# A change to a kernel

A Trainium2 kernel in raw Bass. Each change is traced through the code before it is run; then its result is given, and at the end why.

## The inputs

From the reference program:

~~~python
D_MODEL = 1024
BATCH = 1
SEQ = 512
DEPTH = 2
N_MIXERS = 2
N_HYENA = (DEPTH + 1) // 2
N_RWKV = DEPTH // 2
RMS_EPS = 1e-6
HY_ORDER = 2
HY_N_PROJ = HY_ORDER + 1
HY_SHORT_CONV = 3
HY_EMB = 33
HY_BANDS = (HY_EMB - 1) // 2
HY_FILTER_WIDTH = 64
HY_DECAY_TARGET = 1e-2
HY_FAST_DECAY_PCT = 0.3
HY_SLOW_DECAY_PCT = 1.5
RW_HEAD = 64
RW_HEADS = D_MODEL // RW_HEAD
RW_DECAY_LORA = 64
RW_ICLR_LORA = 64
RW_VRES_LORA = 32
RW_GATE_LORA = 128
RW_GN_EPS = RW_HEAD * 1e-5
RW_N_LERP = 6
D_FF = ((8 * D_MODEL // 3 + 255) // 256) * 256
FFN_CONV = 3
_first_inputs = first_inputs
_narrow_inputs = first_inputs
DEPTH_2 = 1
MLA_HEADS = 4
QK_NOPE_DIM = 64
QK_ROPE_DIM = 32
V_HEAD_DIM = 64
Q_RANK = D_MODEL // 4
KV_RANK = D_MODEL // 8
ROPE_BASE = 10000.0
Q_BLOCK = 128
SG_GROUPS = 4
SG_WIDTH = D_MODEL // 4
SG_CHUNK = 128
CONV_WIDTH = D_MODEL // 4
CONV_K = 3
POOL_WINDOWS = (2, 4, 8, 16)
POOL_WIDTH = D_MODEL // 4
POOL_GROUP = POOL_WIDTH // 4
N_BRANCH = 4
EPS = 1e-6
N_MOD = 6
def setup_inputs(seed=0):
    out = dict(first_inputs(seed))
    for name, value in second_inputs(seed + 1).items():
        if name != "x":
            out[name + "_2"] = value
    for name, value in third_inputs(seed + 2).items():
        if name != "x":
            out[name + "_3"] = value
    return out
def setup_inputs(seed=0):
    import zlib
    import numpy as np
    out = dict(_drawn_inputs(seed))
    spreads = {}
    factors = {'gate_b_2': 3.44,
     'b_dw_3': 5.614,
     'g_conv_ln_3': 3.853,
     'b_conv_ln_3': 3.636,
     'g_out_attn_3': 3.644,
     'g_out_conv_3': 3.742,
     'g_norm2_3': 2.696}
    for name, (base, spread) in spreads.items():
        noise = np.random.default_rng([zlib.crc32(name.encode()), seed]).standard_normal(out[name].shape)
        drawn = base * np.exp(spread * noise) if base else spread * noise
        out[name] = jnp.asarray(drawn.astype(out[name].dtype))
    for name, factor in factors.items():
        out[name] = (out[name] * factor).astype(out[name].dtype)
    return out
~~~

## The kernel

This version passes the check below. Parts that the changes do not touch are left out, as marked.

~~~python
from contextlib import ExitStack, nullcontext
import numpy as np
import concourse.bass as bass
from concourse import mybir
F32 = mybir.dt.float32
F32R = mybir.dt.float32r
I32 = mybir.dt.int32
ACT = mybir.ActivationFunctionType
ALU = mybir.AluOpType
AX = mybir.AxisListType
P = 128
S = 512
D = 1024
DT = D // P
# ... lines 15 to 17 left out
RING = 4
AHEAD = 3
SLAB = 1024
BANKS = 4
# ... lines 22 to 61 left out
STREAM = [
    ("hy_in", 24, 1, 24), ("hy_kdft", 0, 0, 2), ("hy_udft", 0, 0, 2), ("hy_idft", 8, 0, 2), ("hy_out", 8, 1, 8),
    ("up0", 2 * F1T, 1, 2 * F1T), ("down0", 8, 3, 24),
    ("rw_lora1", 4, 1, 3), ("rw_r", 8, 1, 8), ("rw_k", 8, 1, 8), ("rw_v", 8, 1, 8), ("rw_a2", 8, 0, 1),
# ... lines 66 to 78 stand in the diff
        self.name, self.tiles, self.per_tile, self.slabs = name, tiles, per_tile, slabs
        self.slab0, self.tile0, self.shared0 = slab0, tile0, shared0
        self.split0 = self.run_end = None
STAGE = {}
NSLAB = _tile = _shared = 0
for _name, _n, _s, _all in STREAM:
    STAGE[_name] = Stage(_name, _n, _s, _all, NSLAB, _tile, _shared)
# ... lines 86 to 89 left out
for _run in SPLIT:
    for _name in _run:
        STAGE[_name].split0, STAGE[_name].run_end = _split, STAGE[_run[-1]].slab0 + STAGE[_run[-1]].slabs
# ... lines 93 to 96 left out
    def go(self, ins):
        ins.then_inc(self.sem, 1)
        self.n += 1
# ... lines 100 to 108 left out
    def tell(self, *sems):
        self.settle()
        for s in sems:
            self.eng.sem_inc(s, 1)
# ... lines 113 to 117 left out
class Tile:
    def __init__(self, st, j, it, body):
        self.st, self.j, self.it, self.body = st, j, it, body
        self.idx = j if it is None else it * body + j
        self.bank = (st.tile0 + j) % BANKS
    def ready(self):
        v = self.st.slab0 + (self.j + 1) * self.st.per_tile
        return v if self.it is None else self.it * (self.body * self.st.per_tile) + v
    def bank_uses(self):
        v = (self.st.tile0 + self.j) // BANKS
        return v if self.it is None else self.it * (self.body // BANKS) + v
def loop_tiles(eng, st, steps=None, body=8):
    full = st.tiles // body if st.per_tile and st.tiles >= 2 * body else 0
    peel = st.tiles - full * body if full else 0
    for j in range(peel):
        yield Tile(st, j, None, body)
    if full:
        if steps:
            steps.restart()
        with eng.Fori(0, full) as it:
            for j in range(peel, peel + body):
                yield Tile(st, j, it, body)
            if steps:
                steps.restart()
    else:
        for j in range(st.tiles):
            yield Tile(st, j, None, body)
def build(nc, d, out):
    ctx = ExitStack()
    with ctx:
# ... lines 148 to 154 left out
        with nc.sbuf_tensor("w_high", [P, RING, SLAB], F32R) as w_high:
            pass
        scratch = sb("scratch", [P, RING, SLAB])
        def in_arena(*tensors):
            with ExitStack() as place:
                return [place.enter_context(nc.sbuf_tensor(n, [P, tiles, S], F32R)) for n, tiles in tensors]
        _, hyH_high = in_arena(("gap8", 40), ("hyena_high", DT))
        ffG_high, ffG_low, _, ffH = in_arena(("ffn1_high", F1T), ("ffn1_low", F1T), ("gap1", 4), ("ffn1_h", 2 * DT))
        _, f_high, f_low, fH = in_arena(("gap2", 16), ("ffn2_high", F2T // 2), ("ffn2_low", F2T // 2),
                                        ("ffn2_h", 2 * DT))
        _, mixB_high, mixA_low, mixB_low, _, mixA_high = in_arena(
            ("gap5", 24), ("mix_b_high", DT), ("mix_a_low", DT), ("mix_b_low", DT), ("gap6", DT), ("mix_a_high", DT))
# ... lines 167 to 172 stand in the diff
            a(nc.scalar.activation(masks[:, 0, P:2 * P + 64], const("causal", 0, P + 64), ACT.Copy))
        arena = sb("arena", [P, NT, S])
        with nc.sbuf_tensor("w_low", [P, RING, SLAB], F32R) as w_low:
            pass
        ring = sb("ring", [P, RING, SLAB])
        X = sb("X", [P, DT, S])
        with nc.sbuf_tensor("h_low", [P, DT, S], F32R) as h_low:
            pass
        H = sb("H", [P, DT, S])
# ... lines 182 to 184 left out
        gp = ctx.enter_context(nc.psum_tensor("gp", [P, BANKS, S], F32))
        aux = ctx.enter_context(nc.psum_tensor("aux", [P, BANKS, S], F32))
        def pcol(name, i=0):
            return par[:, bass.ds(POFF[name] + i, 1)]
# ... lines 189 to 193 left out
        slab_done = sem("slab_done")
        shared_done = sem("shared_done")
        drained = [sem(f"drained{i}") for i in range(BANKS)]
        x_ready = sem("x_ready")
        h_ready = sem("h_ready")
# ... lines 199 to 206 left out
        def slab_wait(pe, slab, it=None, per_it=0):
            v = 16 * (slab // RING + 1)
            pe.wait_ge(landed[slab % RING], v if it is None else it * (16 * per_it // RING) + v)
        def bank_wait(pe, t):
            if t.it is not None or t.st.tile0 + t.j >= BANKS:
                pe.wait_ge(drained[t.bank], t.bank_uses())
        def stream_pe(pe, name, rhs, ksizes=None, width=P, before=None, body=8):
            st = STAGE[name]
            kt = ksizes or [DT] * st.per_tile
            for t in loop_tiles(pe, st, None, body):
                if before:
                    before(t)
                bank_wait(pe, t)
                k = 0
                for s, n in enumerate(kt):
                    slab = st.slab0 + t.j * st.per_tile + s
                    slab_wait(pe, slab, t.it, t.body * st.per_tile)
                    for i in range(n):
                        last = nc.tensor.matmul(gp[0:width, t.bank, :], ring[:, slab % RING, i * P:i * P + width],
                                                rhs(k, t), start=(k == 0), stop=(k == sum(kt) - 1))
                        k += 1
                    last.then_inc(slab_done, 1)
        high_ready, low_ready = sem("high_ready"), sem("low_ready")
        def split_act(act, slab, st, it=None, per_it=0):
            v = 16 * (slab // RING + 1)
            act.wait_ge(landed[slab % RING], v if it is None else it * (16 * per_it // RING) + v)
            nc.scalar.activation(w_high[:, slab % RING, :], ring[:, slab % RING, :], ACT.Copy).then_inc(high_ready, 1)
        def split_first_act(act, name, lo=0, hi=AHEAD):
            st = STAGE[name]
            for s in range(lo, hi):
                split_act(act, st.slab0 + s, st)
        def split_ahead_act(act, t):
            st, per = t.st, t.st.per_tile
            for s in range(per):
                slab = st.slab0 + t.j * per + s
                if t.it is None and slab + AHEAD >= st.run_end:
                    continue
                split_act(act, slab + AHEAD, st, t.it, t.body * per)
# ... lines 245 to 247 left out
        def split_pool(pool, g, run, lo=0, hi=None):
            st = STAGE[run[0]]
            n = (sum(STAGE[name].slabs for name in run) if hi is None else hi) - lo
            slab0, split0, body = st.slab0 + lo, st.split0 + lo, 8
            def low(slab, count):
                pool.wait_ge(high_ready, count)
                nc.gpsimd.tensor_tensor(w_low[:, slab % RING, :], ring[:, slab % RING, :], w_high[:, slab % RING, :],
                                        ALU.subtract).then_inc(low_ready, 1)
            if n >= body:
                with pool.Fori(0, n // body) as it:
                    for j in range(body):
                        low(slab0 + j, it * body + (split0 + j + 1))
            for j in range(n // body * body, n):
                low(slab0 + j, split0 + j + 1)
        def split_pe(pe, name, high, low, ksizes=None, before=None, body=8, beside=None, between=None, opening=0):
            st = STAGE[name]
            kt = ksizes or [DT] * st.per_tile
            def low_wait(t, s):
                j = t.j * st.per_tile + s
                pe.wait_ge(low_ready, st.split0 + j + 1 if t.it is None else
                           t.it * (t.body * st.per_tile) + (st.split0 + j + 1))
            def passes(t, s, i, k):
                if between:
                    between(t.j, k)
                slab, w = st.slab0 + t.j * st.per_tile + s, slice(i * P, (i + 1) * P)
# ... lines 273 to 276 left out
            def opened(tiles):
                for k in range(DT):
                    before(k)
                    for t in tiles:
# ... lines 281 to 284 left out
                        if k == DT - 1:
                            last.then_inc(slab_done, 1)
            if opening:
                opened([Tile(st, j, None, body) for j in range(opening)])
            for t in loop_tiles(pe, st, None, body):
# ... lines 290 to 295 left out
                for s, n in enumerate(kt):
# ... lines 297 to 302 left out
                    last.then_inc(slab_done, 1)
        def tiles_of(tensor, base=0):
            return lambda k: tensor[:, base + k, :]
        h_made, h_high = sem("dft_ready"), sem("spec_read")
        def high_act(act, a, high, shift=None, keep=False):
            for k in range(DT):
# ... lines 309 to 313 left out
                if bias is None or keep:
                    nc.scalar.activation(high(k), H[:, k, :], ACT.Copy).then_inc(h_high, 1)
                else:
                    nc.scalar.activation(high(k), H[:, k, :], ACT.Identity, bias=bias).then_inc(h_high, 1)
        def split_h_dve(dve, v, high, low, make, shift=None):
            def lower(k):
                dve.wait_ge(h_high, n_dve.high + k + 1)
                if shift is None:
                    nc.vector.tensor_tensor(low(k), H[:, k, :], high(k).bitcast(F32), ALU.subtract).then_inc(h_ready, 1)
                else:
                    nc.vector.scalar_tensor_tensor(out=low(k), in0=H[:, k, :], scalar=pcol("b_ada3", shift * DT + k),
                                                   in1=high(k).bitcast(F32), op0=ALU.add,
                                                   op1=ALU.subtract).then_inc(h_ready, 1)
# ... lines 327 to 342 left out
        def split_gain_dve(k, gain, g0, high, low):
            nc.vector.scalar_tensor_tensor(out=low(k), in0=X[:, k, :], scalar=pcol(gain, g0 + k),
                                           in1=high(k).bitcast(F32), op0=ALU.mult, op1=ALU.subtract).then_inc(h_ready, 1)
        def residual_gain_act(act, a, name, gain, g0, high, sq):
            base = n_act.x - DT
            def made(k):
# ... lines 349 to 357 left out
        def residual_gain_dve(dve, v, name, bias, gain, g0, high, low, sq):
            def made(k):
# ... lines 360 to 363 left out
            for t in loop_tiles(dve, STAGE[name], v):
                consume_wait(dve, t)
# ... lines 366 to 369 left out
                v.tell(drained[t.bank], x_ready)
# ... lines 371 to 376 left out
        def inverse_root(act, a, scale, eps, bank=0, into=None):
# ... lines 378 to 389 left out
        def h_parts_before(pe):
            n_pe.h += DT
            base = n_pe.h - DT
            return lambda k: pe.wait_ge(h_ready, base + k + 1)
        def split_tile_dve(dve, v, src, high, low, done):
            v(nc.vector.tensor_copy(high, src))
            v.go(nc.vector.tensor_tensor(low, src, high, ALU.subtract))
            v.tell(done)
        def consume_wait(eng, t):
            st = t.st
            if st.per_tile:
                eng.wait_ge(slab_done, t.ready())
            elif t.j < st.tiles - 1:
                eng.wait_ge(shared_done, st.shared0 + t.j + 1)
            else:
                eng.wait_ge(slab_done, st.slab0 + st.slabs)
        def shared_tile_done(t, last):
            if t.j < t.st.tiles - 1:
                last.then_inc(shared_done, 1)
# ... lines 409 to 419 left out
        def norm_act(act, a, n, src, sq, src_wait, scale, eps="eps", root_wait=None, first=None):
# ... lines 421 to 465 left out
        n_pe, n_act, n_dve = Count(), Count(), Count()
# ... lines 467 to 477 left out
        def pre_norm_act(act, a, first=None):
# ... lines 479 to 486 left out
        def h_before(pe):
            n_pe.h += DT
            need = n_pe.h
            def before(t):
# ... lines 491 to 560 left out
        def hyena_pe(pe):
# ... lines 562 to 596 left out
            split_pe(pe, "hy_in", tiles_of(hyH_high), tiles_of(h_low), before=split_x, body=24, beside=beside)
# ... lines 598 to 652 left out
            split_pe(pe, "hy_out", tiles_of(hyH_high), tiles_of(h_low),
                     before=lambda k: pe.wait_ge(hy_ready, k + 1))
        def hyena_act(act, a):
            act.wait_ge(par_in, 16)
            first = STAGE["hy_in"]
# ... lines 658 to 667 left out
            for t in loop_tiles(act, STAGE["hy_in"], a, body=24):
# ... lines 669 to 708 left out
            residual_gain_act(act, a, "hy_out", "norm_ffn", 0, tiles_of(ffH), arena_tiles(0))
# ... lines 710 to 726 left out
        def hyena_dve(dve, v):
# ... lines 728 to 759 left out
            for t in loop_tiles(dve, STAGE["hy_in"], v, body=24):
# ... lines 761 to 805 left out
            for t in loop_tiles(dve, STAGE["hy_idft"]):
                consume_wait(dve, t)
                u, skip, ps = arena[:, hU + t.j, :], pcol("hy_skip", t.j), gp[:, t.bank, :]
                first, back = u[:, 0:256], u[:, 511:255:-1]
# ... lines 810 to 820 left out
            residual_gain_dve(dve, v, "hy_out", lambda i: pcol("hy_b_out", i), "norm_ffn", 0, tiles_of(ffH),
                              tiles_of(ffH, DT), arena_tiles(0))
# ... lines 823 to 826 left out
        def ffn1_pe(pe, layer):
            def beside(j):
                if j == 1:
                    folded_norm_pe(pe, arena_tiles(ffSQ[layer]), False)
            split_pe(pe, f"up{layer}", tiles_of(ffH), tiles_of(ffH, DT), before=h_parts_before(pe), beside=beside)
            split_pe(pe, f"down{layer}", tiles_of(ffG_high), tiles_of(ffG_low), ksizes=[8, 8, 6],
                     before=lambda k: pe.wait_ge(pair_done, layer * F1T + 2 + k + 1))
# ... lines 834 to 841 left out
        ADA_GROUP = 4
# ... lines 843 to 847 left out
        def ada_dve(dve, v, i, it=None):
# ... lines 849 to 853 left out
            if i % ADA_GROUP == ADA_GROUP - 1:
                first = i - (ADA_GROUP - 1)
# ... lines 856 to 870 left out
        def gated(layer, t, pair):
            n = 2 * (layer * F1T + pair)
            return n if t.it is None else t.it * 8 + n
# ... lines 874 to 1308 left out
            split_pe(pe, "rw_o", tiles_of(hyH_high), tiles_of(ffG_high), before=lambda k: pe.wait_ge(yg_ready, k + 1))
        def rwkv_act(act, a):
            root_norm_act(act, a)
            tiles = list(loop_tiles(act, STAGE["rw_lora1"]))
# ... lines 1313 to 1317 left out
            def high(i):
# ... lines 1319 to 1336 left out
            copy_act(act, a, "rw_r", arena_tiles(wR), done=rkv_ready)
# ... lines 1338 to 1340 left out
            copy_act(act, a, "rw_k", arena_tiles(wK), done=rkv_ready)
            for t in loop_tiles(act, STAGE["rw_v"], a):
# ... lines 1343 to 1423 left out
            residual_gain_act(act, a, "rw_o", "norm_ffn", DT, tiles_of(ffH), arena_tiles(ffSQ[1]))
        def rwkv_pool(pool, g):
# ... lines 1426 to 1429 left out
            def slab(s):
# ... lines 1431 to 1484 left out
        def rwkv_dve(dve, v):
# ... lines 1486 to 1559 left out
            def add(it, lv):
                for d in DIRS:
                    dve.wait_ge(rw_dX, n_lv(it, lv - 1, d))
                    x = side(XS[d], lv, d)
                    nc.vector.tensor_tensor(x, x, side(MIDDLE[d], lv, d), ALU.subtract).then_inc(rw_XS, 1)
# ... lines 1565 to 1675 left out
            def gate(t):
# ... lines 1677 to 1701 left out
            before = []
# ... lines 1703 to 1716 left out
            residual_gain_dve(dve, v, "rw_o", None, "norm_ffn", DT, tiles_of(ffH), tiles_of(ffH, DT),
                              arena_tiles(ffSQ[1]))
# ... lines 1719 to 1726 left out
        def final_gain_act(act, a):
            base = n_act.x - DT
            def made(k):
# ... lines 1730 to 1734 left out
            for t in loop_tiles(act, STAGE["down1"], a):
# ... lines 1736 to 1741 left out
        def final_gain_dve(dve, v, beside):
            def made(k):
# ... lines 1744 to 1748 left out
            for t in loop_tiles(dve, STAGE["down1"], v):
                consume_wait(dve, t)
                x = X[:, t.j, :]
                v.go(nc.vector.tensor_tensor(x, gp[:, t.bank, :], x, ALU.add))
                v.tell(drained[t.bank], x_ready)
# ... lines 1754 to 1791 left out
        def in2_scale(dve, v, t):
            consume_wait(dve, t)
# ... lines 1794 to 1820 left out
        at_score, at_max, at_exp, at_norm, at_tr, at_pt, at_pv = (
# ... lines 1822 to 1830 left out
        def attention_pe(pe, A, beside=None):
# ... lines 1832 to 1841 left out
            def values(i):
# ... lines 1843 to 1847 left out
                last.then_inc(at_pv, 1)
# ... lines 1849 to 1869 left out
        def attention_act(act, A, beside=None):
            def copy(i):
                u, n = A.units[i], A.u0 + i
                act.wait_ge(at_tr, n + 1)
                if n >= 2:
                    act.wait_ge(at_pv, n - 1)
                nc.scalar.activation(A.pt(n)[:, 0:u.nk], gp[:, 3, 0:u.nk], ACT.Copy).then_inc(at_pt, 1)
            def exp(i):
                u, n = A.units[i], A.u0 + i
                act.wait_ge(at_max, n + 1)
                if n >= 2:
                    act.wait_ge(at_tr, n - 1)
                nc.scalar.activation(A.p(n)[:, 0:u.nk], gp[:, n % A.banks, 0:u.nk], ACT.Exp, bias=stat(n, 1),
                                     scale=A.scale if u.root is None else u.root,
                                     accum_out=stat(n, 2)).then_inc(at_exp, 1)
            exp(0)
            for i in range(len(A.units)):
                if i + 1 < len(A.units):
                    exp(i + 1)
                copy(i)
                if beside:
                    beside(i)
        def attention_dve(dve, v, A, beside=None):
            def maximum(i):
                u, n = A.units[i], A.u0 + i
                dve.wait_ge(at_score, n + 1)
                v(nc.vector.tensor_reduce(stat(n, 0), gp[:, n % A.banks, 0:u.nk], AX.X, ALU.max))
                if u.root is None:
                    nc.vector.tensor_scalar(stat(n, 1), stat(n, 0), -A.scale, None, ALU.mult).then_inc(at_max, 1)
                else:
                    nc.vector.tensor_scalar(stat(n, 1), stat(n, 0), u.root, -1.0, ALU.mult, ALU.mult).then_inc(at_max, 1)
            maximum(0)
            maximum(1)
            for i, u in enumerate(A.units):
                n = A.u0 + i
                dve.wait_ge(at_exp, n + 1)
                v(nc.vector.reciprocal(stat(n, 3), stat(n, 2)))
                p = A.p(n)[:, 0:u.nk]
                nc.vector.tensor_scalar(p, p, stat(n, 3), None, ALU.mult).then_inc(at_norm, 1)
                if i + 2 < len(A.units):
                    maximum(i + 2)
                if beside:
                    beside(i)
# ... lines 1913 to 1915 left out
        def ffn2_pe(pe, b):
            before = h_parts_before(pe)
            for i, half_ in enumerate("ab"):
                if i:
                    split_pe(pe, f"ff1{half_}_{b}", tiles_of(fH), tiles_of(fH, DT))
                else:
                    split_pe(pe, f"ff1{half_}_{b}", tiles_of(fH), tiles_of(fH, DT), before=before, body=16,
                             opening=AHEAD)
                first = F2T * (b - 2) + F2H * i + 2
                split_pe(pe, f"ff2{half_}_{b}", tiles_of(f_high), tiles_of(f_low), ksizes=[DT] * 2,
                         before=lambda k: pe.wait_ge(f_ready, first + k + 1))
        def ffn2_pool(pool, g, b):
            split_pool(pool, g, (f"ff1a_{b}", f"ff2a_{b}", f"ff1b_{b}", f"ff2b_{b}"))
        def ffn2_relu_act(act, a, b, i):
            base = F2T * (b - 2) + F2H * i
            for t in loop_tiles(act, STAGE[f"ff1{'ab'[i]}_{b}"], a):
                split_ahead_act(act, t)
                consume_wait(act, t)
                act.wait_ge(f_ready, at(base + 1, t, 1))
                a.go(nc.scalar.activation(arena[:, fT + t.j % 2, :], gp[:, t.bank, :], ACT.Relu))
                a.tell(drained[t.bank], relu_ready)
# ... lines 1937 to 1945 left out
        bCQ, bCKV, bKR, bU, bV, bCX, bCB, bCC, bP, bQ, bG, bOUT = 0, 2, 3, 4, 6, 8, 10, 12, 14, 48, 32, 16
# ... lines 1947 to 1957 left out
        RP = slice(NOPE, QKD)
        sm_in = sem("sm_in")
        in2_ready = sem("in2_ready")
        sgw_ready, sgt_psum, sgt_ready, sg_psum, sg_out = (sem(x) for x in "sgw_ready sgt_psum sgt_ready sg_psum sg_out".split())
        pooled, pool_psum, pool_out, conv_out = (sem(x) for x in "pooled pool_psum pool_out conv_out".split())
# ... lines 1963 to 1968 stand in the diff
                          aux[(h % 2) * 64:(h % 2) * 64 + 64, 1 + h // 2, qb * P:(qb + 1) * P])
                     for h in range(MLA_H) for qb in range(4)]
        MLA = Attention(mla_units, lambda n: arena[:, 10 + n % 2, :], lambda n: arena[:, 12 + n % 2, :],
# ... lines 1972 to 1984 stand in the diff
                if j == 1:
                    final_sums_pe(pe)
                if j == 6:
                    norm_pe(pe, 2, bsq)
                if j == 8:
                    norm_pe(pe, 1, arena_tiles(bOUT + 2))
                if j == 10:
                    pe.wait_ge(in2_ready, 8)
                    sum_pe(pe, 2, arena_tiles(bV))
                if j == 13:
                    norm_pe(pe, 2, arena_tiles(bOUT + 3))
            split_pe(pe, "in2", tiles_of(bH), tiles_of(bH, DT), before=h_parts_before(pe), body=16, beside=beside)
            split_pe(pe, "gate2a", tiles_of(bH), tiles_of(bH, DT))
            pe.wait_ge(sm_in, 16 * 4)
            pe.wait_ge(pooled, 2)
            for i in range(2):
# ... lines 2001 to 2020 stand in the diff
                    last = nc.tensor.transpose(aux[:, i, n * P:(n + 1) * P], arena[:, bV + i, n * P:(n + 1) * P], ident)
                last.then_inc(sgt_psum, 1)
            for b in (2, 3):
                branch(b)
            pe.wait_ge(sgw_ready, 1)
            pe.wait_ge(sgt_ready, 2)
            for g in range(4):
                rows = slice((g % 2) * 64, (g % 2) * 64 + 64)
# ... lines 2029 to 2031 left out
                for n in range(4):
                    last = nc.tensor.matmul(aux[rows, g // 2, n * P:(n + 1) * P],
                                            arena[:, bOUT + g // 2, n * P + (g % 2) * 64:n * P + (g % 2) * 64 + 64],
                                            SGW[:, g * P:(g + 1) * P], start=False, stop=(n == 3), skip_group_check=True)
# ... lines 2036 to 2043 stand in the diff
            for h in range(MLA_H):
                for k in range(2):
                    last = nc.tensor.matmul(gp[0:QKD, h, :], UQ[:, k, h * QKD:(h + 1) * QKD], arena[:, bCQ + k, :],
                                            start=(k == 0), stop=(k == 1))
                last.then_inc(mq_psum, 1)
# ... lines 2049 to 2054 stand in the diff
                nc.tensor.matmul(aux[0:QKD, 0, :], const("perm_mla")[0:QKD], arena[0:QKD, bQ + h, :], start=True,
                                 stop=True).then_inc(mrot, 1)
# ... lines 2057 to 2062 stand in the diff
            last.then_inc(mv_psum, 1)
# ... lines 2064 to 2074 stand in the diff
            constants_pe(3)
# ... lines 2076 to 2089 stand in the diff
            n_dve.sq += DT
            dve.wait_ge(stat_ready, n_dve.sums)
# ... lines 2092 to 2097 left out
        o_ready = sem("o_ready")
        def two_act(act, a):
            for t in loop_tiles(act, STAGE["in2"], a, body=16):
                split_ahead_act(act, t)
# ... lines 2102 to 2104 left out
                a.go(nc.scalar.activation(arena[:, t.j, :], gp[:, t.bank, :],
                                          ACT.Gelu_apprx_tanh if bU <= t.j < bCX else ACT.Copy))
                a.tell(drained[t.bank], in2_ready)
                if t.j == 2:
                    for k in range(3):
                        nc.scalar.activation(arena[:, bOUT + k, :], arena[:, bCQ + k, :], ACT.Square).then_inc(sq_ready, 1)
# ... lines 2111 to 2118 left out
                if t.j == 11:
                    act.wait_ge(ln_c, 1)
                    for k in range(2):
                        nc.scalar.activation(arena[:, bOUT + 3 + k, :], arena[:, bV + k, :], ACT.Square).then_inc(sq_ready, 1)
                if t.j == 13:
                    inverse_root(act, a, 1.0 / 256, "eps")
            def gates(name, first, free):
                for t in loop_tiles(act, STAGE[name], a, body=16):
                    split_ahead_act(act, t)
                    act.wait_ge(in2_scaled, PAST + (32 if free else 16) + t.j + 1)
                    if free:
                        act.wait_ge(merged, t.j + 1)
                    a.go(nc.scalar.activation(arena[:, bG + t.j, :], gp[:, t.bank, :], ACT.Sigmoid,
                                              bias=pcol("gate_b2", first + t.j)))
                    a.tell(drained[t.bank])
# ... lines 2134 to 2141 stand in the diff
            split_first_act(act, "gate2b")
            gates("gate2b", 0, True)
            round_masks_act(a, mask2)
# ... lines 2145 to 2150 stand in the diff
            act.wait_ge(mroped, 1)
            for h in range(MLA_H):
                a.go(nc.scalar.activation(arena[RP, bQ + 4 + h, :], arena[RP, bKR, :], ACT.Copy))
                act.wait_ge(mk_psum, h + 1)
                nc.scalar.activation(arena[0:NOPE, bQ + 4 + h, :], gp[0:NOPE, h, :], ACT.Copy).then_inc(mk_ready, 1)
# ... lines 2156 to 2167 stand in the diff
            copy_act(act, a, "ff2a_2", arena_tiles(0), done=o_ready)
            ffn2_relu_act(act, a, 2, 1)
            squares_beside_act(act, a, "ff2b_2", arena_tiles(0), arena_tiles(8), lambda k: act.wait_ge(o_sum, k + 1))
# ... lines 2171 to 2188 left out
        def two_dve(dve, v):
# ... lines 2190 to 2212 left out
            def short_conv(i):
                z, y = arena[:, bCC + i, :], arena[:, bOUT + 4 + i, :]
                v(nc.vector.tensor_tensor(z, z, arena[:, bCX + i, :], ALU.mult))
                v(nc.vector.tensor_scalar(y, z, pcol("conv_w2", 4 + i), None, ALU.mult))
                for k in (1, 0):
                    lag = 2 - k
# ... lines 2219 to 2226 stand in the diff
                dst = arena[:, bOUT + 2 + lv % 2, :]
# ... lines 2228 to 2232 left out
                if lv == 2 * i + 1:
                    v.go(nc.vector.tensor_tensor(x, RCNT[:, i, :], x, ALU.subtract))
                    v.tell(pooled)
            for t in loop_tiles(dve, STAGE["gate2a"], v, body=16):
# ... lines 2237 to 2248 left out
            def gated(b):
                for t in loop_tiles(dve, STAGE[f"br2_{b}"]):
                    g, m = arena[:, bG + (b % 2) * DT + t.j, :], H[:, t.j, :]
                    consume_wait(dve, t)
                    if b == 2:
                        v.go(nc.vector.tensor_tensor(m, gp[:, t.bank, :], g, ALU.mult))
                        v.tell(drained[t.bank], merged)
                    else:
                        v(nc.vector.tensor_tensor(g, gp[:, t.bank, :], g, ALU.mult))
# ... lines 2258 to 2271 stand in the diff
                x = arena[RP, bKR, :] if h == 0 else arena[RP, bQ + h - 1, :]
                dve.wait_ge(mrot, h + 1)
                v.go(nc.vector.tensor_tensor(TMP[RP], aux[RP, 0, :], SIN[RP], ALU.mult))
# ... lines 2275 to 2283 stand in the diff
            ffn2_square_dve(dve, v, 2, 0)
            ffn2_square_dve(dve, v, 2, 1)
            for t in loop_tiles(dve, STAGE["ff2b_2"], v):
                o = arena[:, t.idx, :]
                dve.wait_ge(o_ready, DT + t.j + 1)
                consume_wait(dve, t)
                v.go(nc.vector.tensor_tensor(o, gp[:, t.bank, :], o, ALU.add))
                v.tell(drained[t.bank], o_sum)
# ... lines 2292 to 2436 left out
        def three_pe(pe):
# ... lines 2438 to 2509 left out
            split_pe(pe, "in3a", tiles_of(H3_high), tiles_of(H3_low), before=h_parts_before(pe), between=beside_in3a, opening=AHEAD)
            split_pe(pe, "in3b", tiles_of(H3_high), tiles_of(H3_low), between=beside_in3b)
            st = STAGE["v3"]
            for t in loop_tiles(pe, st):
                bank_wait(pe, t)
                for k in range(DT):
                    slab = st.slab0 + k // 2
                    if t.j == 0 and k % 2 == 0:
                        slab_wait(pe, slab)
# ... lines 2519 to 2527 left out
                    if t.j == st.tiles - 1 and k % 2:
                        last.then_inc(slab_done, 1)
# ... lines 2530 to 2622 left out
        def out3_pe(pe, channel_sum):
            st = STAGE["out3"]
            tiles = list(loop_tiles(pe, st))
# ... lines 2626 to 2671 left out
            for t in loop_tiles(act, STAGE["in3a"]):
# ... lines 2673 to 2682 left out
            for t in loop_tiles(act, STAGE["in3b"]):
# ... lines 2684 to 2723 left out
            def beside(i):
                if i == 0:
                    taps(20, len(TAPS))
                if i in (2, 6):
                    act.wait_ge(cv_prod, i // 4 + 1)
                    a.go(nc.scalar.activation(arena[:, dCV + 2 + i // 4, :], aux[:, 3, :], ACT.Identity,
                                              bias=pcol("b_dw3", 2 + i // 4)))
                    a.tell(cv_freed)
                if i in (4, 8, 12):
                    kept(i // 4 - 1)
                if i == 8:
                    act.wait_ge(cv_sum, USED + 1)
                    nc.scalar.activation(CV_MEAN, aux[:, 3, :], ACT.Copy, scale=-1.0 / 512).then_inc(cv_stat, 1)
                if i in (9, 10):
                    for k in (2 * i - 18, 2 * i - 17):
                        act.wait_ge(ln_c, 2 + k)
                        square(k, cv_sq)
                if i in (7, 11, 15):
                    head_norm_root(i // 4 - 1)
                if i == 13:
                    channel_root(1)
# ... lines 2745 to 2804 left out
        def modulated_norm_dve(dve, v, gain, high, low, shift=None):
# ... lines 2806 to 2810 left out
        def gated_residual_dve(dve, v, name, gate, body=8, sq=None):
# ... lines 2812 to 2930 left out
            def beside(i):
                if i < 5:
                    rounds(3, 5 + 2 * i, 7 + 2 * i)
                elif i < 8:
                    select(3, range(3 * i - 15, 3 * i - 12))
                if i in (5, 9, 13):
                    head_squares(i // 4 - 1)
                if i in (8, 12):
                    head_norms(i // 4 - 2)
# ... lines 2940 to 2963 left out
        def load_slabs(sp, lo, hi, beside=None, every=1):
# ... lines 2965 to 3191 left out
    for (n, _, _, s), part in zip(STREAM, out):
# ... lines 3193 to 3236 left out
        np.triu(np.ones((P, P), np.float32))], axis=1))
# ... lines 3238 to 3274 left out
~~~

## The check

Each version is built for the chip and then run in the instruction-level simulator with its race detector on. The run must end, and the outputs must be finite and agree with the reference within bounds. A version can fail by a data race, a semaphore race, a deadlock, NaN or inf, wrong values, a read of memory that it has not written, or a refusal by the build. The simulator fills memory that was never written with NaN and refuses most reads of bytes that still belong to an earlier tile.

## Change 1, to the kernel above

~~~diff
--- before.py
+++ after.py
@@ -66,13 +66,13 @@
     ("rw_w2", 16, 0, 1), ("rw_g2", 8, 0, 1), ("rw_o", 8, 1, 8),
     ("up1", 2 * F1T, 1, 2 * F1T), ("down1", 8, 3, 24),
     ("in2", 16, 1, 16), ("gate2a", 16, 1, 16), ("br2_2", 8, 0, 2), ("br2_3", 8, 0, 2), ("gate2b", 16, 1, 16),
-    ("br2_0", 8, 0, 2), ("br2_1", 8, 0, 2), ("out2", 8, 1, 8),
+    ("br2_1", 8, 0, 2), ("br2_0", 8, 0, 2), ("out2", 8, 1, 8),
     ("ff1a_2", F2T // 2, 1, F2T // 2), ("ff2a_2", 8, 2, 16), ("ff1b_2", F2T // 2, 1, F2T // 2), ("ff2b_2", 8, 2, 16),
     ("in3a", 7, 1, 7), ("in3b", 14, 1, 14), ("v3", 4, 0, 4), ("out3", 8, 1, 8),
     ("ff1a_3", F2T // 2, 1, F2T // 2), ("ff2a_3", 8, 2, 16), ("ff1b_3", F2T // 2, 1, F2T // 2), ("ff2b_3", 8, 2, 16),
 ]
-SPLIT = [("hy_in",), ("hy_out", "up0", "down0"), ("rw_r", "rw_k", "rw_v"), ("rw_o", "up1", "down1", "in2", "gate2a"), ("gate2b",),
-         ("ff1a_2", "ff2a_2", "ff1b_2", "ff2b_2", "in3a", "in3b"),
+SPLIT = [("hy_in",), ("hy_out", "up0", "down0"), ("rw_r", "rw_k", "rw_v"), ("rw_o", "up1", "down1", "in2", "gate2a", "br2_2", "br2_3", "gate2b", "br2_1", "br2_0", "out2",
+          "ff1a_2", "ff2a_2", "ff1b_2", "ff2b_2", "in3a", "in3b"),
          ("ff1a_3", "ff2a_3", "ff1b_3", "ff2b_3")]
 class Stage:
     def __init__(self, name, tiles, per_tile, slabs, slab0, tile0, shared0):
@@ -167,6 +167,7 @@
         _, bH = in_arena(("gap3", 48), ("in2_h", 2 * DT))
         _, H3_high, _, H3_low = in_arena(("gap4", 21), ("in3_high", DT), ("gap7", 24), ("in3_low", DT))
         _, mask2, _, sel3, _, mask3 = in_arena(("gap9", 30), ("mask2", 1), ("gap10", 4), ("sel3", 3), ("gap11", 10), ("mask3", 1))
+        _, br_high, br_low = in_arena(("gap12", 12), ("br_high", 4), ("br_low", 8))
         EYE, CAUSAL, CHUNKED = slice(0, P), slice(P, 2 * P), slice(2 * P, 2 * P + 64)
         def round_masks_act(a, masks):
             a.go(nc.scalar.activation(masks[:, 0, EYE], ident, ACT.Copy))
@@ -1963,6 +1964,13 @@
         mq_psum, mq_ready, mrot, mroped, mk_psum, mk_ready, mv_psum, mv_ready, trig, mla_out = (
             sem(x) for x in "mq_psum mq_ready mrot mroped mk_psum mk_ready mv_psum mv_ready trig mla_out".split())
         merged = sem("merged")
+        pool_high, mla_high, out_high, weighed = rw_mb, rw_mk, rw_kvq, rw_RT
+        SCANNED = 2 * DT
+        BRANCH = ((br_low, 4, 0), (br_high, 2, 2), (br_high, 0, 4), (br_high, 2, 6))
+        TWO = ("in2", "gate2a", "br2_2", "br2_3", "gate2b", "br2_1", "br2_0", "out2")
+        AT_OUT = STAGE["out2"].slab0 - STAGE["in2"].slab0
+        SG_BANKS = (1, 2, 3, 1, 0, 3, 0, 3)
+        SG_BESIDE = {0: 4, 3: 5, 6: 6, 9: 7}
         mla_units = [Unit(arena[0:QKD, bQ + h, qb * P:(qb + 1) * P], arena[0:QKD, bQ + 4 + h, 0:(qb + 1) * P],
                           (qb * P, mask2[:, 0, CAUSAL]), (qb + 1) * P,
                           lambda b, h=h: VM[:, b, h * VH:(h + 1) * VH],
@@ -1972,13 +1980,22 @@
                         float(QKD) ** -0.5, 0, mask2[:, 0, EYE])
         bsq = arena_tiles(bOUT)
         def two_pool(pool, g):
-            split_pool(pool, g, ("in2", "gate2a"), 0, AHEAD)
+            split_pool(pool, g, TWO, 0, AHEAD)
             pool.wait_ge(slab_done, STAGE["in2"].slab0)
             for dst, name in ((sm[:, 0:2048], "sm2"), (SGB, "sg_b"), (RCNT, "rcnt")):
                 pool.dma_start(dst, d[name]).then_inc(sm_in, 16)
             pool.dma_start(POS.bitcast(I32), d["pos"].partition_broadcast(P)).then_inc(sm_in, 16)
-            split_pool(pool, g, ("in2", "gate2a"), AHEAD)
-            split_pool(pool, g, ("gate2b",))
+            split_pool(pool, g, TWO, AHEAD, AT_OUT)
+            def add(b, k):
+                pool.wait_ge(merged, (2 + (b == 0)) * DT + k + 1)
+                pool.wait_ge(weighed, SCANNED + (b == 0) * DT + k + 1)
+                nc.gpsimd.tensor_tensor(H[:, k, :], H[:, k, :], arena[:, bG + b * DT + k, :], ALU.add).then_inc(merged, 1)
+            for k in range(DT):
+                add(1, k)
+            split_pool(pool, g, TWO, AT_OUT, AT_OUT + 2)
+            for k in range(DT):
+                add(0, k)
+            split_pool(pool, g, TWO, AT_OUT + 2)
             ffn2_pool(pool, g, 2)
         def two_pe(pe):
             def beside(j):
@@ -2001,20 +2018,30 @@
                 for h in (LO, HI):
                     last = nc.tensor.matmul(aux[h, 2 + i, :], POOLW[h, i, :], arena[h, bP + i, :], start=True, stop=True)
                 last.then_inc(pool_psum, 1)
+            def branch_tile(b, t, bank):
+                made, st = (mla_out, sg_out, conv_out, pool_out)[b], STAGE[f"br2_{b}"]
+                high, at_high, at_low = BRANCH[b]
+                for k in range(2):
+                    if t.j == 0:
+                        pe.wait_ge(made, k + 1)
+                        pe.wait_ge(low_ready, st.split0 + k + 1)
+                    slab, w = (st.slab0 + k) % RING, slice(t.j * P, (t.j + 1) * P)
+                    for q, (wt, x) in enumerate(((w_high, high[:, at_high + k, :]), (w_high, br_low[:, at_low + k, :]),
+                                                 (w_low, high[:, at_high + k, :]))):
+                        last = nc.tensor.matmul(bank, wt[:, slab, w], x, start=(k == 0 and q == 0), stop=(k == 1 and q == 2))
+                    if t.j == st.tiles - 1:
+                        last.then_inc(slab_done, 1)
+                shared_tile_done(t, last)
             def branch(b):
-                pe.wait_ge((mla_out, sg_out, conv_out, pool_out)[b], 2)
-                st = STAGE[f"br2_{b}"]
-                for t in loop_tiles(pe, st):
+                for t in loop_tiles(pe, STAGE[f"br2_{b}"]):
                     bank_wait(pe, t)
-                    for k in range(2):
-                        slab = st.slab0 + k
-                        if t.j == 0:
-                            slab_wait(pe, slab)
-                        last = nc.tensor.matmul(gp[:, t.bank, :], ring[:, slab % RING, t.j * P:(t.j + 1) * P],
-                                                arena[:, bOUT + 2 * b + k, :], start=(k == 0), stop=(k == 1))
-                        if t.j == st.tiles - 1:
-                            last.then_inc(slab_done, 1)
-                    shared_tile_done(t, last)
+                    branch_tile(b, t, gp[:, t.bank, :])
+            def sg_branch(j):
+                gate = STAGE["gate2b"].tile0 + DT + j
+                pe.wait_ge(drained[gate % BANKS], gate // BANKS + 1)
+                if j in (3, 6, 7):
+                    pe.wait_ge(weighed, SCANNED + j - 1)
+                branch_tile(1, Tile(STAGE["br2_1"], j, None, 8), aux[:, SG_BANKS[j], :])
             pe.wait_ge(ln_ready, 2)
             for i in range(2):
                 for n in range(4):
@@ -2036,8 +2063,10 @@
                 if g % 2:
                     last.then_inc(sg_psum, 1)
             split_pe(pe, "gate2b", tiles_of(bH), tiles_of(bH, DT))
+            for j in (0, 1):
+                sg_branch(j)
             for b in range(BANKS):
-                pe.wait_ge(drained[b], (STAGE["br2_0"].tile0 - b + BANKS - 1) // BANKS)
+                pe.wait_ge(drained[b], (STAGE["br2_1"].tile0 - b + BANKS - 1) // BANKS)
             pe.wait_ge(lat_ready, 3)
             pe.wait_ge(sgt_ready, 2)
             pe.wait_ge(sg_out, 2)
@@ -2049,6 +2078,8 @@
             pe.wait_ge(stat_ready, n_pe.sums)
             nc.tensor.matmul(aux[0:QKD, 0, :], const("perm_mla")[0:QKD], arena[0:QKD, bKR, :], start=True,
                              stop=True).then_inc(mrot, 1)
+            for j in (2, 3):
+                sg_branch(j)
             for h in range(MLA_H):
                 pe.wait_ge(mq_ready, h + 1)
                 pe.wait_ge(mroped, h + 1)
@@ -2057,6 +2088,7 @@
                 nc.tensor.matmul(gp[0:NOPE, h, :], WK[:, h * NOPE:(h + 1) * NOPE], arena[:, bCKV, :], start=True,
                                  stop=True).then_inc(mk_psum, 1)
             pe.wait_ge(pool_out, 2)
+            pe.wait_ge(weighed, SCANNED + 3)
             for tk in range(4):
                 last = nc.tensor.matmul(aux[:, 2 + tk // 2, (tk % 2) * 256:(tk % 2) * 256 + 256],
                                         arena[:, bCKV, tk * P:(tk + 1) * P], WV, start=True, stop=True)
@@ -2064,11 +2096,10 @@
             pe.wait_ge(mk_ready, MLA_H)
             pe.wait_ge(mv_ready, 1)
             pe.wait_ge(mroped, MLA_H + 1)
-            attention_pe(pe, MLA)
-            for b in (0, 1):
-                branch(b)
-            pe.wait_ge(merged, 4 * DT)
-            stream_pe(pe, "out2", lambda k, t: H[:, k, :])
+            pe.wait_ge(weighed, SCANNED + 4)
+            attention_pe(pe, MLA, lambda i: sg_branch(SG_BESIDE[i]) if i in SG_BESIDE else None)
+            branch(0)
+            split_pe(pe, "out2", tiles_of(bH), tiles_of(bH, DT), before=h_parts_before(pe), opening=2)
             folded_norm_pe(pe, arena_tiles(8))
             constants_pe(3)
             norm_pe(pe, DT, Hk)
@@ -2076,14 +2107,13 @@
             ffn2_pe(pe, 2)
             folded_norm_pe(pe, arena_tiles(8))
             constants_pe(3)
-        def post_norm_act(act, a, name, ready, first):
+        def post_norm_act(act, a, name, ready):
             for t in loop_tiles(act, STAGE[name], a):
+                split_ahead_act(act, t)
                 consume_wait(act, t)
                 a.go(nc.scalar.activation(arena[:, t.j, :], gp[:, t.bank, :], ACT.Copy))
                 a.tell(drained[t.bank], ready)
                 nc.scalar.activation(arena[:, 8 + t.j, :], arena[:, t.j, :], ACT.Square).then_inc(sq_ready, 1)
-                if t.j == DT - 2:
-                    split_first_act(act, first)
             norm_act(act, a, 0, None, None, None, 1.0 / D)
         def post_norm_dve(dve, v, gain):
             n_dve.sums += 1
@@ -2134,8 +2164,9 @@
             gates("gate2a", 2 * DT, False)
             for i in range(2):
                 act.wait_ge(pool_psum, i + 1)
-                nc.scalar.activation(arena[:, bOUT + 6 + i, :], aux[:, 2 + i, :], ACT.Copy,
-                                     scale=pcol("pool_scale2", i)).then_inc(pool_out, 1)
+                nc.scalar.activation(br_high[:, 2 + i, :], aux[:, 2 + i, :], ACT.Copy,
+                                     scale=pcol("pool_scale2", i)).then_inc(pool_high, 1)
+            split_first_act(act, "br2_3", 1, 2)
             for i in range(2):
                 act.wait_ge(sgt_psum, i + 1)
                 nc.scalar.activation(arena[:, bOUT + i, :], aux[:, i, :], ACT.Copy).then_inc(sgt_ready, 1)
@@ -2145,6 +2176,7 @@
             act.wait_ge(trig, 1)
             for x in (SIN, COS):
                 nc.scalar.activation(x[RP], x[RP], ACT.Sin).then_inc(trig_done, 1)
+            split_first_act(act, "br2_0", 1, 2)
             for h in range(MLA_H):
                 act.wait_ge(mq_psum, h + 1)
                 nc.scalar.activation(arena[0:QKD, bQ + h, :], gp[0:QKD, h, :], ACT.Copy).then_inc(mq_ready, 1)
@@ -2156,12 +2188,21 @@
             act.wait_ge(mv_psum, 1)
             nc.scalar.activation(VM, aux[:, 2:4, :].rearrange("p a (c n) -> p (a c) n", c=2),
                                  ACT.Copy).then_inc(mv_ready, 1)
-            attention_act(act, MLA)
-            act.wait_ge(at_pv, len(mla_units))
-            act.wait_ge(sg_psum, 2)
-            for i in range(2):
-                nc.scalar.activation(arena[:, bOUT + i, :], aux[:, 1 + i, :], ACT.Copy).then_inc(mla_out, 1)
-            post_norm_act(act, a, "out2", o_ready, "ff1a_2")
+            def mla_part(i):
+                act.wait_ge(at_pv, 8 * (i + 1))
+                nc.scalar.activation(br_low[:, 4 + i, :], aux[:, 1 + i, :], ACT.Copy).then_inc(mla_high, 1)
+            def beside(i):
+                if i == 9:
+                    mla_part(0)
+                if i in (13, 14):
+                    split_first_act(act, "out2", i - 13, i - 12)
+            attention_act(act, MLA, beside)
+            mla_part(1)
+            for k in range(DT):
+                act.wait_ge(merged, 3 * DT + k + 1)
+                nc.scalar.activation(bH[:, k, :], H[:, k, :], ACT.Copy).then_inc(out_high, 1)
+            split_first_act(act, "out2", 2, 3)
+            post_norm_act(act, a, "out2", o_ready)
             pre_norm_act(act, a)
             high_act(act, a, tiles_of(fH))
             ffn2_relu_act(act, a, 2, 0)
@@ -2219,8 +2260,8 @@
                     v(nc.vector.scalar_tensor_tensor(out=y[:, lag:S], in0=z[:, 0:S - lag],
                                                      scalar=pcol("conv_w2", 2 * k + i), in1=y[:, lag:S],
                                                      op0=ALU.mult, op1=ALU.add))
-                v.go(nc.vector.tensor_tensor(y, y, arena[:, bCB + i, :], ALU.mult))
-                v.tell(conv_out)
+                v(nc.vector.tensor_tensor(y, y, arena[:, bCB + i, :], ALU.mult))
+                split_tile_dve(dve, v, y, br_high[:, i, :], br_low[:, 4 + i, :], conv_out)
             def pool_level(i, lv):
                 x, lag = arena[:, bP + i, :], 1 << lv
                 src = arena[:, bOUT + 2 + (lv - 1) % 2, :] if lv else x
@@ -2258,14 +2299,29 @@
                         dve.sem_inc(drained[t.bank], 1)
                         v.go(nc.vector.tensor_tensor(m, m, g, ALU.add))
                         v.tell(merged)
+            def weigh(b, t, bank):
+                g = arena[:, bG + b * DT + t.j, :]
+                consume_wait(dve, t)
+                v.go(nc.vector.tensor_tensor(g, bank, g, ALU.mult))
+                v.tell(drained[t.bank], weighed)
+            def weigh_sg(j):
+                weigh(1, Tile(STAGE["br2_1"], j, None, 8), aux[:, SG_BANKS[j], :])
+            for i in range(2):
+                dve.wait_ge(pool_high, SCANNED + i + 1)
+                nc.vector.scalar_tensor_tensor(out=br_low[:, 6 + i, :], in0=aux[:, 2 + i, :], scalar=pcol("pool_scale2", i),
+                                               in1=br_high[:, 2 + i, :].bitcast(F32), op0=ALU.mult,
+                                               op1=ALU.subtract).then_inc(pool_out, 1)
             for b in (2, 3):
                 gated(b)
             for i in range(2):
                 dve.wait_ge(sg_psum, i + 1)
-                v.go(nc.vector.tensor_tensor(arena[:, bOUT + 2 + i, :], aux[:, i, :], arena[:, bU + i, :], ALU.mult))
-                v.tell(sg_out)
+                y = arena[:, bOUT + 2 + i, :]
+                v(nc.vector.tensor_tensor(y, aux[:, i, :], arena[:, bU + i, :], ALU.mult))
+                split_tile_dve(dve, v, y, br_high[:, 2 + i, :], br_low[:, 2 + i, :], sg_out)
             for t in loop_tiles(dve, STAGE["gate2b"], v, body=16):
                 in2_scale(dve, v, t)
+            for j in (0, 1):
+                weigh_sg(j)
             dve.wait_ge(trig_done, 2)
             v(nc.vector.tensor_scalar(SIN[RP], SIN[RP], const("rsign")[RP], None, ALU.mult))
             for h in range(MLA_H + 1):
@@ -2275,9 +2331,30 @@
                 v(nc.vector.tensor_tensor(x, x, COS[RP], ALU.mult))
                 v.go(nc.vector.tensor_tensor(x, x, TMP[RP], ALU.add))
                 v.tell(mroped)
-            attention_dve(dve, v, MLA)
-            for b in (0, 1):
-                gated(b)
+                if h in (1, 3):
+                    weigh_sg(2 + h // 2)
+            def mla_part(i):
+                dve.wait_ge(mla_high, SCANNED + i + 1)
+                nc.vector.tensor_tensor(br_low[:, i, :], aux[:, 1 + i, :], br_low[:, 4 + i, :].bitcast(F32),
+                                        ALU.subtract).then_inc(mla_out, 1)
+            def beside(i):
+                if i - 1 in SG_BESIDE:
+                    weigh_sg(SG_BESIDE[i - 1])
+                if i == 11:
+                    mla_part(0)
+            def out_low(k):
+                dve.wait_ge(out_high, SCANNED + k + 1)
+                nc.vector.tensor_tensor(bH[:, DT + k, :], H[:, k, :], bH[:, k, :].bitcast(F32),
+                                        ALU.subtract).then_inc(h_ready, 1)
+            attention_dve(dve, v, MLA, beside)
+            mla_part(1)
+            for t in loop_tiles(dve, STAGE["br2_0"]):
+                weigh(0, t, gp[:, t.bank, :])
+                if t.j > 1:
+                    out_low(t.j - 2)
+            out_low(DT - 2)
+            out_low(DT - 1)
+            n_dve.h += DT
             folds_dve(dve, v, arena_tiles(8))
             post_norm_dve(dve, v, "norm_mix_post2")
             split_norm_dve(dve, v, "norm_ffn_pre2", fH)
~~~

### Trace

1. The diff, hunk by hunk.
 - STREAM: `br2_1` moves ahead of `br2_0`, which touches slab0, tile0 and shared0.
 - SPLIT: one run now spans `rw_o` to `in3b`, with all `br2_*`, `gate2b` and `out2` inside. It touches `high_ready`, `low_ready` and `w_low`.
 - Arena: `br_high` (4 tiles from 12) and `br_low` (8 tiles from 16).
 - Names: `pool_high, mla_high, out_high, weighed` alias four `rw_*` semaphores, with `SCANNED = 16`; tables of banks are added.
 - `two_pool`: split runs over `TWO`, and new `add(b, k)` on GpSimd into `H`, using `merged` and `weighed`.
 - PE: `branch_tile` with three products, `sg_branch` into aux banks, `out2` through `split_pe` on `bH`.
 - ACT: `post_norm_act` splits ahead; pool, MLA and out highs are written.
 - DVE: low parts, `weigh`, `weigh_sg`, `mla_part`, `out_low`; `gated` stays for b = 2, 3 only.

2. STREAM order. Both branches have 8 tiles and 2 slabs, so totals and the later bases do not move. The PE's drain loop names `br2_1`, now the first of the two, and `consume_wait` takes its shared0 from the table. Consistent.

3. Arena bytes. `br_high` is tiles 12 to 15, which are `bCC` (12, 13) and `bP` (14, 15). `br_low` is tiles 16 to 23, which are `bOUT`..`bOUT+7`. Does the conv split overwrite what it still reads? `y` is tile 20+i, `z` is tile 12+i. The high goes to `br_high[:, i]` = 12+i after the last read of `z`, and the low goes to `br_low[:, 4+i]` = 20+i, element for element over `y`. `v(...)` stands in front of the split, as for the earlier dependent steps. `conv_out` is told afterwards. Closed.

4. Pool and SG highs share tiles 14, 15. ACT writes the pool high after `act.wait_ge(pool_psum, i + 1)`, so the matmul that read `bP` is complete. DVE writes the SG high after `gated(3)`, whose last `consume_wait` is `slab_done` at the end of `br2_3`. The readers are finished, so the overlap is ordered.

5. MLA parts. `br_low[:, 4+i]` (tiles 20, 21) was the conv low, and its PE reads in `br2_2` end long before the attention. The Pt buffers of attention are tiles 12, 13, formerly the conv high, likewise consumed. `mla_part(0)` waits for `at_pv` 8, half of the 16 units, which covers heads 0 and 1 in aux bank 1. The DVE low waits for `mla_high` at 16+i+1. Ordered on the printed lines, given that the aliased semaphore stands at 16, a count set in lines left out.

6. GpSimd operands. `add` reads and writes `H` and `arena`, both SBUF. The Trainium skill's PSUM page forbids GpSimd any PSUM operand, and none appears here.

7. Counts of `weighed`. `weigh_sg` runs j = 0, 1, then 2, 3 in the rope loop at h = 1 and h = 3, then 4 to 7 beside units 1, 4, 7 and 10. That gives 16 + 8 = 24. `weigh(0, ...)` then takes it to 32. `add(1, k)` wants 16+k+1 (17..24), and `add(0, k)` wants 16+8+k+1 (25..32). Each value is the one reached by the producer of `g` tile k, so this wait can be met.

8. Counts of `merged`. Increments before any `add`: in `gated(2)`, `v.tell(drained[t.bank], merged)`; in `gated(3)`, `v.tell(merged)`. `tell` does `s` += 1 once. `br2_b` has per_tile 0, so `loop_tiles` gives 8 unrolled tiles. After `gated(2)` the value is 8, after `gated(3)` 16. `for b in (2, 3): gated(b)` is the only remaining call, because the diff removes `for b in (0, 1): gated(b)`.

9. The only other printed increment of `merged` is the one carried by `add` itself: `.then_inc(merged, 1)`. Its wait is `pool.wait_ge(merged, (2 + (b == 0)) * DT + k + 1)`. For b = 1, k = 0 this is 2·8 + 0 + 1 = 17. Question: who supplies the 17th? DVE stops at 16 and the first `add` would make 17 only after it has passed its own wait. For k = 3 the need is 20, while the three preceding adds could give at most 19. For k = 7 it is 24 against 23. For b = 0, k = 0 it is 25 against 24. Every trip waits for its own increment.

10. Could a hidden increment lift the count? `merged = sem("merged")` is made at the two-block. The passing code's `act.wait_ge(merged, t.j + 1)` in `gates("gate2b", 0, True)` guards reuse of gate tile j: j = 0..7 needs `gated(2)` tile j and j = 8..15 needs `gated(3)` tile j−8, so the count starts at zero and one per tile. Its former `pe.wait_ge(merged, 4 * DT)` also fits 8 per branch. New ACT code waits for `3 * DT + k + 1`, 25 to 32, which is what `add(0, k)` would give counting from 16. An extra increment by 1 from DVE would break none of these as `>=`, but no printed line makes one and the counting does not call for one.

11. Consequence. GpSimd halts at `add(1, 0)` and never gets to `split_pool(pool, g, TWO, AT_OUT, AT_OUT + 2)`. ACT reaches `act.wait_ge(merged, 25)` and stays there, so `out_high` never rises, DVE stops in `out_low(0)` at `SCANNED + 1`, and PE stops for the low weights or `h_ready` in `out2`. No other engine increments `merged`, so nothing releases the cycle.

12. Remaining places, briefly. SG aux banks: j = 3 uses bank 1 after `weighed` 18, so tiles 0 and 1 are drained; j = 6 and j = 7 (banks 0, 3) wait for 21 and 22, covering tile 4 (bank 0) and tile 5 (bank 3). V matmuls wait for 19 before reusing banks 2 and 3, and attention waits for 20. These agree with the table.

13. Weighing. The aliased tiles and PSUM banks close on named waits. The `merged` wait in `add` is one whole branch too high and is unmeetable on every schedule, independent of timing. It lies before any output of the block is made. The forecast is a hang, with GpSimd standing at 17 against 16.

Verdict before the run: it deadlocks (chance of passing: 4 in 100).

### Result

The version deadlocked.

~~~text
DeadlockException: Deadlock detected!
simulate(): machine quiescent with 30 timeline(s) still parked — deadlock:
  core 0 I-1067: parked on SemWait { wait: SyncWait { sync_type: semaphore, id: 237, ant_name: Some("merged"), wait_mode: sem_ge_imm, wait_value: Some(17), wait_reg: None }, receive_overhead_ns: 8 }
  core 0 I-11608: parked on SemWait { wait: SyncWait { sync_type: semaphore, id: 109, ant_name: Some("drained3"), wait_mode: sem_ge_imm, wait_value: Some(72), wait_reg: None }, receive_overhead_ns: 29 }
  core 0 I-18523: parked on SemWait { wait: SyncWait { sync_type: semaphore, id: 237, ant_name: Some("merged"), wait_mode: sem_ge_imm, wait_value: Some(25), wait_reg: None }, receive_overhead_ns: 8 }
[cut]
~~~

## Trying a fix

Step 9 found it: `merged` (id 237) wanted at 17 is `add(1, 0)`, and at 25 the first `out_high` wait. `drained3` at 72 follows: tile 291, j = 7 of `br2_0`, needs j = 3 weighed, but DVE stops in `out_low(0)`. The repair drops the wait's own increment, its `+ 1`.

~~~diff
--- before.py
+++ after.py
@@ -1988,5 +1988,5 @@
             split_pool(pool, g, TWO, AHEAD, AT_OUT)
             def add(b, k):
-                pool.wait_ge(merged, (2 + (b == 0)) * DT + k + 1)
+                pool.wait_ge(merged, (2 + (b == 0)) * DT + k)
                 pool.wait_ge(weighed, SCANNED + (b == 0) * DT + k + 1)
                 nc.gpsimd.tensor_tensor(H[:, k, :], H[:, k, :], arena[:, bG + b * DT + k, :], ALU.add).then_inc(merged, 1)
~~~

The waits become 16 to 23 and 24 to 31: both `gated` branches plus the adds already issued. Each add then raises the count by one, and ACT's 25 to 32 are reached as each tile of `H` becomes final. No increment escapes the count. The parked `drained3` wait shows that attention completes; the remaining risk is a hidden fault in the `out2` split or its `bH` tiles. Chance of passing: 77 in 100.

The patched version passed the check.

The pass confirms that the one wait was the fault and that nothing behind it in the `out2` split or the `bH` tiles fails the check; the patched version was not run on a chip. It cures the hang and keeps the whole change. It asks for more order than the data need: each add waits for the add before it, on another tile of `H`.

## Why change 1 failed

The deciding rule comes from the code: a wait cannot need the increment of the instruction behind it. Before the change DVE did all the adding to `H`, in its own order, and `add` did not exist; PE waited for 4 · 8 only after the last of them. No timing enters, so a chip would hang as well (not run).

The trace in hindsight. Steps 8 and 9 decided it: 16 supplied, 17 wanted.

Step 11, "PE stops for the low weights or `h_ready` in `out2`", is false: tile 7 of `br2_0` needs tile 3's bank drained, and DVE stops after tile 2, so PE never leaves `branch(0)`. Its "No other engine increments `merged`" holds only for what is still to come: DVE does too, 16 times, all spent.

Step 10, "would break none of these", is false: one extra count makes 25 after `add(1, 7)`, so ACT could read `H` before `add(0, 0)`.

Step 13's "one whole branch too high" measures the wait against the tiles that the data need; to make it meetable, one count less was enough, as the patch shows.

Step 5 rested on a count in left-out lines; the pass of the patched version bears that count out in the simulator.

To carry over. When an engine both waits on and increments one semaphore, compare the value of each wait with the increments that can come before it: those of the other producers and the engine's own earlier ones.
